# A change to a kernel

A Trainium2 kernel in Tile. Each change is traced through the code before it is run; then its result is given, and at the end why.

## The inputs

From the reference program:

~~~python
D_MODEL = 1024
BATCH = 1
SEQ = 1024
DEPTH = 2
MIX_WIDTH = D_MODEL
LRU_WIDTH = MIX_WIDTH // 2
LRU_HEADS = 8
LRU_HEAD_DIM = LRU_WIDTH // LRU_HEADS
LRU_CONV_WIDTH = 4
LRU_C = 8.0
SB_HEADS = 8
SB_HEAD_DIM = (MIX_WIDTH - LRU_WIDTH) // SB_HEADS
SB_WIDTH = SB_HEADS * SB_HEAD_DIM
Q_BLOCK = 128
IN_PROJ_WIDTH = 2 * LRU_WIDTH + 3 * SB_WIDTH
CONF_WIDTH = D_MODEL
CONF_CONV_WIDTH = 31
D_FF = 4 * D_MODEL
RMS_EPS = 1e-6
LN_EPS = 1e-5
N_EVEN = (DEPTH + 1) // 2
N_ODD = DEPTH // 2
kernel_name = "hybrid_rglru_stickbreak_conformer_trunk"
~~~

The reference program's inputs, by name, type and shape:

~~~text
x: float32 [1, 1024, 1024]
ev_norm_g: float32 [1, 1024]
ev_w_in: float32 [1, 1024, 2560]
ev_conv_w: float32 [1, 4, 512]
ev_conv_b: float32 [1, 512]
ev_gate_a_w: float32 [1, 8, 64, 64]
ev_gate_a_b: float32 [1, 512]
ev_gate_x_w: float32 [1, 8, 64, 64]
ev_gate_x_b: float32 [1, 512]
ev_lam: float32 [1, 512]
ev_w_out: float32 [1, 1024, 1024]
od_norm_g: float32 [1, 1024]
od_pw1_w: float32 [1, 1024, 2048]
od_pw1_b: float32 [1, 2048]
od_dw_w: float32 [1, 31, 1024]
od_dw_b: float32 [1, 1024]
od_ln_g: float32 [1, 1024]
od_ln_b: float32 [1, 1024]
od_pw2_w: float32 [1, 1024, 1024]
od_pw2_b: float32 [1, 1024]
mlp_norm_g: float32 [2, 1024]
mlp_w1: float32 [2, 1024, 4096]
mlp_w2: float32 [2, 4096, 1024]
final_g: float32 [1024]
~~~

## The kernel

This version passes the check below.

~~~python
from contextlib import ExitStack, nullcontext
import concourse.bass as bass
import concourse.tile as tile
from concourse import mybir
from concourse.masks import make_identity
from concourse._compat import with_exitstack
F32 = mybir.dt.float32
F32R = mybir.dt.float32r
BF16 = mybir.dt.bfloat16
AF = mybir.ActivationFunctionType
ALU = mybir.AluOpType
PSUM = bass.MemoryType.PSUM
P = 128
D = 1024
S = 1024
C = 512
NCH = S // C
KT = D // P
NH = 2
TT = C // P
FF = 4096
KCONV = 31
HALO = KCONV - 1
G = 4
RMS_EPS = 1e-6
LN_EPS = 1e-5
@with_exitstack
def tile_hybrid_trunk(
    ctx: ExitStack,
    tc: tile.TileContext,
    x_in, ev_norm_g, ev_w_in, ev_conv_w, ev_conv_b, ev_gate_a_w, ev_gate_a_b,
    ev_gate_x_w, ev_gate_x_b, ev_lam, ev_w_out, od_norm_g, od_pw1_w, od_pw1_b,
    od_dw_w, od_dw_b, od_ln_g, od_ln_b, od_pw2_w, od_pw2_b, mlp_norm_g, mlp_w1,
    mlp_w2, final_g, out,
):
    nc = tc.nc
    V, A, T, Q = nc.vector, nc.scalar, nc.tensor, nc.gpsimd
    cp = ctx.enter_context(tc.tile_pool(name="cp", bufs=1))
    hp_ = ctx.enter_context(tc.tile_pool(name="hp", bufs=48))
    wp = ctx.enter_context(tc.tile_pool(name="wp", bufs=4))
    lp = ctx.enter_context(tc.tile_pool(name="lp", bufs=8))
    sp = ctx.enter_context(tc.tile_pool(name="sp", bufs=12))
    ps = ctx.enter_context(tc.tile_pool(name="ps", bufs=2, space=PSUM))
    def ht(name, dt=F32R):
        return hp_.tile([P, C], dt, tag="h", name=name)
    def hf(name):
        return ht(name, F32)
    def xt_(name, dt=F32):
        return ht(name, dt)
    def lt(name):
        return lp.tile([P, HALO + C], F32, tag="l", name=name)
    def mm_ps(name):
        return mmp[0].tile([P, C], F32, tag="mm", bufs=mmp[1], name=name)
    def m1_ps(name):
        return mmp[0].tile([P, C], F32, tag="m1", bufs=2, name=name)
    def tr_ps(name):
        return ps.tile([P, C], F32, tag="tr", bufs=2, name=name)
    ident = cp.tile([P, P], F32, name="ident")
    make_identity(nc, ident)
    ident_b = cp.tile([P, P], BF16, name="ident_b")
    make_identity(nc, ident_b)
    mask = cp.tile([P, P], BF16, name="mask")
    Q.memset(mask, 0.0)
    Q.affine_select(out=mask, in_=mask, pattern=[[-1, P]], compare_op=ALU.is_gt,
                    fill=-1e30, base=0, channel_multiplier=1)
    mhalf = cp.tile([P, 1], F32, name="mhalf")
    Q.memset(mhalf, -0.5)
    waiting, credit = [], [0.0]
    def paced(ins, n):
        credit[0] = credit[0] + n if waiting else 0.0
        while waiting and credit[0] >= 1:
            with tc.issue_after(ins.ins):
                waiting.pop(0)()
            credit[0] -= 1
    def raw_tile(name):
        return wp.tile([P, 2048], F32, tag="raw", bufs=2, name=name)
    def split_w(raw, name):
        hi = wp.tile([P, 1024], F32R, tag="wh", bufs=4, name=f"wh_{name}")
        lo = wp.tile([P, 1024], F32R, tag="wl", bufs=4, name=f"wl_{name}")
        A.copy(hi, raw)
        paced(V.tensor_tensor(lo, raw, hi.bitcast(F32), op=ALU.subtract), 1)
        return hi, lo
    def col_units(w, c0, c1, name):
        raw = raw_tile(f"raw_{name}")
        wk = w.rearrange("(k p) m -> p k m", p=P)
        if c1 == c0 + P:
            r3 = raw.rearrange("p (k m) -> p k m", k=KT)
            nc.sync.dma_start(r3, wk[:, :, c0:c0 + 2 * P])
            srcs = [r3[:, :, i * P:(i + 1) * P] for i in range(2)]
        else:
            r4 = raw.rearrange("p (i k m) -> p i k m", i=2, k=KT)
            srcs = [r4[:, i] for i in range(2)]
            for r, c in zip(srcs, (c0, c1)):
                nc.sync.dma_start(r, wk[:, :, c:c + P])
        def unit(i):
            hi = wp.tile([P, KT, P], F32R, tag="wh", bufs=4, name=f"wh_{name}{i}")
            lo = wp.tile([P, KT, P], F32R, tag="wl", bufs=4, name=f"wl_{name}{i}")
            A.copy(hi, srcs[i])
            paced(V.tensor_tensor(lo, srcs[i], hi.bitcast(F32), op=ALU.subtract), 2)
            return hi, lo
        return unit
    def row_load(w, k0, c0, name):
        raw = raw_tile(f"raw_{name}")
        ks = [k0 + i for i in range(4)] if isinstance(k0, int) else list(k0)
        i = 0
        while i < 4:
            n = 1
            while i + n < 4 and ks[i + n] == ks[i] + n:
                n += 1
            nc.sync.dma_start(raw[:, i * C:(i + n) * C].rearrange("p (k m) -> p k m", k=n),
                              w[ks[i] * P:(ks[i] + n) * P, c0:c0 + C].rearrange("(k p) m -> p k m", p=P))
            i += n
        return raw
    def row_unit(raw, i, name):
        hi, lo = split_w(raw[:, i * 1024:(i + 1) * 1024], f"{name}{i}")
        return [(hi[:, j * C:(j + 1) * C], lo[:, j * C:(j + 1) * C]) for j in range(2)]
    def row_units(w, k0, c0, name):
        raw = row_load(w, k0, c0, name)
        return row_unit(raw, 0, name) + row_unit(raw, 1, name)
    def mm3(acc, prs):
        n = len(prs)
        for i, ((lh, ll), (rh, rl)) in enumerate(prs):
            T.matmul(acc, ll, rh, start=(i == 0), stop=False)
            T.matmul(acc, lh, rl, start=False, stop=False)
            T.matmul(acc, lh, rh, start=False, stop=(i == n - 1))
    def colmm(acc, unit, hT):
        hi, lo = unit
        mm3(acc, [((hi[:, k, :], lo[:, k, :]), hT[k]) for k in range(KT)])
    def split(src, name):
        hi, lo = ht(f"{name}h"), ht(f"{name}l")
        A.copy(hi, src)
        V.tensor_tensor(lo, src, hi.bitcast(F32), op=ALU.subtract)
        return hi, lo
    def rstd_of(xt, junk, name, vector=False):
        rs = sp.tile([P, 1], F32, tag="rs", name=f"rs_{name}")
        if vector:
            st = sp.tile([P, NH, 6], F32, tag="st", name=f"nst_{name}")
            for h in range(NH):
                V.bn_stats(st[:, h, :], xt[h])
            mv = sp.tile([P, 2], F32, tag="mv", name=f"nmv_{name}")
            V.bn_aggr(mv, st)
            V.scalar_tensor_tensor(rs, mv[:, 0:1], mv[:, 0:1], mv[:, 1:2], op0=ALU.mult, op1=ALU.add)
            Q.tensor_scalar(rs, rs, RMS_EPS, None, op0=ALU.add)
        else:
            ss = sp.tile([P, 2], F32, tag="ss", name=f"ss_{name}")
            for h in range(NH):
                A.activation(junk, xt[h], AF.Square, accum_out=ss[:, h:h + 1])
            Q.tensor_tensor(rs, ss[:, 0:1], ss[:, 1:2], op=ALU.add)
            Q.tensor_scalar(rs, rs, 1.0 / D, RMS_EPS, op0=ALU.mult, op1=ALU.add)
        Q.tensor_tensor(rs, rs, mhalf, op=ALU.pow)
        return rs
    def norm(xt, g, g0, temp, name):
        res = []
        for _ in norm_parts(xt, g, g0, temp, name, TT, res):
            pass
        return res
    def norm_parts(xt, g, g0, temp, name, nt, res):
        rs = []
        for t0 in range(0, TT, nt):
            ts = slice(t0 * P, (t0 + nt) * P)
            for h in range(NH):
                xn = [temp(f"xn_{name}{h}{t}")[:, :C] for t in range(t0, t0 + nt)]
                for t in range(t0, t0 + nt):
                    if h == 0:
                        rs.append(rstd_of(xt[t], xn[t - t0], f"{name}{t}", name == "e0" and t % 2 == 1))
                    V.tensor_scalar(xn[t - t0], xt[t][h], rs[t], None, op0=ALU.mult)
                for kk in range(KT // NH):
                    k = h * (KT // NH) + kk
                    pt = tr_ps(f"nps_{name}{k}")[:, :nt * P]
                    for i in range(nt):
                        T.transpose(pt[:, i * P:(i + 1) * P], xn[i][:, kk * P:(kk + 1) * P], ident)
                    if t0 == 0:
                        res.append((ht(f"hh_{name}{k}"), ht(f"hl_{name}{k}")))
                    hi, lo = res[k]
                    gk = vec(g, g0 + k)
                    ins = A.activation(hi[:, ts], pt, AF.Identity, scale=gk)
                    ins2 = V.scalar_tensor_tensor(lo[:, ts], pt, gk, hi[:, ts].bitcast(F32), op0=ALU.mult,
                                                  op1=ALU.subtract)
                    yield ins, ins2
    def load_x(c, temp, name, ts=range(TT)):
        xt = []
        for t in ts:
            r = (c * TT + t) * P
            hs = [temp(f"{name}{c}{t}{h}") for h in range(NH)]
            for h in range(NH):
                nc.sync.dma_start(hs[h], x_in[0, r:r + P, h * C:(h + 1) * C])
            xt.append(hs)
        return xt
    def rows_into_x(acts, ws, h, xt, name):
        for t in range(TT):
            acc = mm_ps(f"o_{name}{t}")
            mm3(acc, [((a[0][:, t * P:(t + 1) * P], a[1][:, t * P:(t + 1) * P]), w)
                      for a, w in zip(acts, ws)])
            paced(V.tensor_tensor(xt[t][h], acc, xt[t][h], op=ALU.add), 1.5)
    def mlp(layer, hT, xt, name):
        acts, units = {}, {}
        def m1(f):
            if f % 2 == 0:
                units[f] = units[f + 1] = col_units(mlp_w1[layer], f * P, (f + 1) * P, f"w1{name}{f}")
            acc = m1_ps(f"m1_{name}{f}")
            colmm(acc, units[f](f % 2), hT)
            r = bt(f"r_{name}{f}")
            A.activation(r, acc, AF.Relu)
            hi, lo = bt(f"ah_{name}{f}", F32R), bt(f"al_{name}{f}", F32R)
            A.activation(hi, r, AF.Square)
            A.activation(r, r, AF.Square)
            paced(V.tensor_tensor(lo, r, hi.bitcast(F32), op=ALU.subtract), 2.5)
            acts[f] = (hi, lo)
        def m2(g, h):
            ws = row_units(mlp_w2[layer], g * G, h * C, f"w2{name}{g}{h}")
            rows_into_x([acts[g * G + i] for i in range(G)], ws, h, xt, f"{name}{g}{h}")
        NF = FF // P
        order = [(m1, f) for f in range(G)]
        for g in range(NG):
            n = (g + 1) * G
            order += [(m1, n)] if n < NF else []
            order += [(m2, g, 0), (m2, g, 1)]
            order += [(m1, f) for f in range(n + 1, min(n + G, NF))]
        return [(i, lambda s=s: s[0](*s[1:])) for i, s in enumerate(order)]
    NG = FF // (G * P)
    w_in = ev_w_in[0]
    y = [[None] * KT for _ in range(NCH)]
    dp = ctx.enter_context(tc.tile_pool(name="dp", bufs=1, space=bass.MemoryType.DRAM))
    with tc.tile_pool(name="p1", bufs=1) as p1, tc.tile_pool(name="ps1", bufs=1, space=PSUM) as ps1:
        mmp = (ps1, 2)
        def qt(name):
            return p1.tile([P, C], F32R, tag="q", bufs=7, name=name)
        def rt(name):
            return p1.tile([P, C], F32, tag="r", bufs=3, name=name)
        def at(name):
            return p1.tile([P, C + 8], F32, tag="a", bufs=6, name=name)
        def yt(name):
            return p1.tile([P, C], F32, tag="y", bufs=2, name=name)
        vecs = {}
        def load_vecs(groups, dma, name):
            rows = [(nm, ap.rearrange("a (k p) -> (a k) p", p=P)) for nm, ap in groups]
            nrow = sum(r.shape[0] for _, r in rows)
            t = cp.tile([P, nrow], F32, name=f"vec{name}")
            raw, off = lt(f"vraw{name}"), 0
            for nm, ap in rows:
                n = ap.shape[0]
                dma(raw[off:off + n, :P], ap)
                vecs[nm] = (t, off)
                off += n
            pt = tr_ps(f"vecps{name}")
            T.transpose(pt[:, :nrow], raw[:nrow, :P], ident[:nrow, :nrow])
            V.tensor_copy(t, pt[:, :nrow])
        def vec(nm, i):
            t, off = vecs[nm]
            return t[:, off + i:off + i + 1]
        NB = 2
        xa = load_x(0, xt_, "xa", range(NB))
        load_vecs([("ev_g", ev_norm_g)], nc.scalar.dma_start, "e")
        wraw = [row_load(w_in, 0, 2048, "v0")]
        xa += load_x(0, xt_, "xa", range(NB, TT))
        wraw.append(row_load(w_in, 4, 2048, "v1"))
        xa2 = load_x(1, xt_, "xa")
        vt, wv, hT = [], [], [[]]
        def v_cols(c, ts=range(TT)):
            for t in ts:
                acc = mm_ps(f"v{c}{t}")
                mm3(acc, [((hT[c][k][0][:, t * P:(t + 1) * P], hT[c][k][1][:, t * P:(t + 1) * P]), wv[k])
                          for k in range(KT)])
                v_ = xt_(f"vt{c}{t}")
                A.copy(v_, acc)
                vt.append(v_)
        for i, (ins, ins2) in enumerate(norm_parts(xa, "ev_g", 0, at, "e0", NB, hT[0])):
            if i < KT and i % 2 == 0:
                with ExitStack() as st:
                    if i >= KT // 2:
                        st.enter_context(tc.issue_after(ins.ins))
                        st.enter_context(tc.issue_after(ins2.ins))
                    wv.extend(row_unit(wraw[i // 4], i // 2 % 2, f"v{i // 4}"))
            if i % KT == KT - 1:
                v_cols(0, range(i // KT * NB, (i // KT + 1) * NB))
        hT.append(norm(xa2, "ev_g", 0, at, "e1"))
        v_cols(1)
        load_vecs([("conv_b", ev_conv_b), ("ga_b", ev_gate_a_b), ("gx_b", ev_gate_x_b), ("lam", ev_lam),
                   ("conv_w", ev_conv_w[0]), ("od_g", od_norm_g), ("mlp_g", mlp_norm_g),
                   ("pw1_b", od_pw1_b), ("dw_b", od_dw_b), ("ln_g", od_ln_g), ("ln_b", od_ln_b)],
                  nc.sync.dma_start, "r")
        dwT = cp.tile([P, KCONV * KT], F32, name="dwT")
        nr = KCONV * KT // 2
        dw_rows = od_dw_w[0].rearrange("t (k p) -> (t k) p", p=P)
        for h in range(2):
            draw = lt(f"draw{h}")
            nc.sync.dma_start(draw[:nr, :P], dw_rows[h * nr:(h + 1) * nr])
            pt = tr_ps("dwps")
            T.transpose(pt[:, :nr], draw[:nr, :P], ident[:nr, :nr])
            V.tensor_copy(dwT[:, h * nr:(h + 1) * nr], pt[:, :nr])
        lam = vecs["lam"][0][:, vecs["lam"][1]:vecs["lam"][1] + 4]
        lc = [cp.tile([P, 4], F32, name=f"lc{i}") for i in range(6)]
        V.tensor_scalar(lc[0], lam, -1.0, None, op0=ALU.mult)
        V.tensor_tensor(lc[0], lc[0], lam, op=ALU.min)
        V.memset(lc[1], 2.718281828459045)
        Q.tensor_tensor(lc[1], lc[1], lc[0], op=ALU.pow)
        V.tensor_scalar(lc[2], lc[1], 2.0, None, op0=ALU.add)
        V.reciprocal(lc[3], lc[2])
        V.tensor_tensor(lc[2], lc[1], lc[3], op=ALU.mult)
        V.tensor_tensor(lc[3], lc[2], lc[2], op=ALU.mult)
        V.tensor_scalar(lc[4], lc[3], 1.0 / 17.0, None, op0=ALU.mult)
        for d in (15.0, 13.0, 11.0, 9.0, 7.0, 5.0, 3.0):
            V.scalar_tensor_tensor(lc[4], lc[4], 1.0 / d, lc[3], op0=ALU.add, op1=ALU.mult)
        V.scalar_tensor_tensor(lc[4], lc[4], 1.0, lc[2], op0=ALU.add, op1=ALU.mult)
        V.tensor_scalar(lc[5], lam, 0.0, 4.0, op0=ALU.min, op1=ALU.mult)
        c4 = cp.tile([P, 4], F32, name="c4")
        V.scalar_tensor_tensor(c4, lc[4], -8.0, lc[5], op0=ALU.mult, op1=ALU.add)
        gaw, gxw = [p1.tile([P, 4, P], F32, name=n) for n in ("gaw", "gxw")]
        for gw, src in ((gaw, ev_gate_a_w), (gxw, ev_gate_x_w)):
            Q.memset(gw, 0.0)
            s4 = src[0].rearrange("(c h) i j -> h i c j", h=2)
            for h in range(2):
                nc.sync.dma_start(gw[h * 64:(h + 1) * 64, :, h * 64:(h + 1) * 64], s4[h])
        last = [None] * 4
        LAST = (3, 7)
        SETS = ((0, 1, 2, 4), (3, 5, 6, 7))
        def keep(c, k, t):
            y[c][k] = t
            if k not in LAST:
                y[c][k] = dp.tile([P, C], F32, name=f"yd{c}{k}")
                nc.sync.dma_start(y[c][k], t)
        def lru(m, xr, gt):
            xc = [lt(f"xc{m}{c}")[:, :C] for c in range(NCH)]
            nt, ig = [None] * NCH, [None] * NCH
            def decay(c):
                A.activation(xc[c], xr[c][:, 3:3 + C], AF.Identity, bias=vec("conv_b", m),
                             scale=vec("conv_w", 12 + m))
                for k in range(3):
                    V.scalar_tensor_tensor(xc[c], xr[c][:, k:k + C], vec("conv_w", 4 * k + m), xc[c],
                                           op0=ALU.mult, op1=ALU.add)
                pr = tr_ps(f"pr{m}{c}")
                T.matmul(pr, gaw[:, m, :], xc[c], start=True, stop=True)
                nt[c] = rt(f"nt{m}{c}")
                A.activation(nt[c], pr, AF.Sigmoid, bias=vec("ga_b", m))
                A.activation(nt[c], nt[c], AF.Tanh, scale=c4[:, m:m + 1])
                return A.activation(nt[c], nt[c], AF.Relu, scale=-1.0)
            def gate(c):
                pi = tr_ps(f"pi{m}{c}")
                T.matmul(pi, gxw[:, m, :], xc[c], start=True, stop=True)
                ig[c] = rt(f"ig{m}{c}")
                A.activation(ig[c], pi, AF.Sigmoid, bias=vec("gx_b", m))
                V.tensor_tensor(ig[c], ig[c], xc[c], op=ALU.mult)
            def gelu(c):
                gl = xc[c]
                A.activation(gl, gt[c], AF.Square, scale=0.044715 ** 0.5)
                V.scalar_tensor_tensor(gl, gl, 1.0, gt[c], op0=ALU.add, op1=ALU.mult)
                A.activation(gl, gl, AF.Tanh, scale=0.7978845608028654)
                V.scalar_tensor_tensor(gt[c], gl, 1.0, gt[c], op0=ALU.add, op1=ALU.mult)
            def scan(c):
                sq = xr[c][:, :C]
                A.activation(nt[c], nt[c], AF.Identity, bias=1.0)
                rc = xc[c]
                for b in range(4):
                    V.reciprocal(rc[:, b * P:(b + 1) * P], nt[c][:, b * P:(b + 1) * P])
                A.activation(nt[c], rc, AF.Identity, bias=-1.0, scale=2.0)
                V.scalar_tensor_tensor(sq, rc, 2.0, sq, op0=ALU.mult, op1=ALU.mult)
                V.tensor_tensor(ig[c], ig[c], sq, op=ALU.mult)
                hh = rc
                V.tensor_tensor_scan(hh, nt[c], ig[c], 0.0 if c == 0 else last[m], op0=ALU.mult, op1=ALU.add)
                if c < NCH - 1:
                    last[m] = sp.tile([P, 1], F32, tag=f"lh{m}", bufs=1, name=f"lh{m}{c}")
                    Q.tensor_copy(last[m], hh[:, C - 1:C])
                V.scalar_tensor_tensor(gt[c], gt[c], 0.5, hh, op0=ALU.mult, op1=ALU.mult)
                keep(c, m, gt[c])
            with tc.high_priority(offset=140):
                decay(0)
                gate(0)
                ins = decay(1)
            with tc.issue_after(ins.ins):
                for c in range(NCH):
                    A.activation(xr[c][:, :C], nt[c], AF.Sqrt)
            gelu(0)
            scan(0)
            gate(1)
            gelu(1)
            scan(1)
        def lru_cols(m):
            u = col_units(w_in, 512 + m * P, m * P, f"xg{m}")
            xr, gt = [], []
            for i in range(2):
                un = u(i)
                for c in range(NCH):
                    acc = mm_ps(f"xg{i}{m}{c}")
                    colmm(acc, un, hT[c])
                    t_ = lt(f"xgt{i}{m}{c}")
                    if i == 0:
                        A.copy(t_[:, 3:3 + C], acc)
                        if c == 0:
                            Q.memset(t_[:, 0:3], 0.0)
                        else:
                            Q.tensor_copy(t_[:, 0:3], xr[0][:, C:C + 3])
                        xr.append(t_)
                    else:
                        A.copy(t_[:, :C], acc)
                        gt.append(t_[:, :C])
            lru(m, xr, gt)
        def attention(c, hp, q1, q2, ks):
            av = ps1.tile([P, C], F32, tag="av", bufs=1, name=f"av{hp}{c}")
            order = None
            for tt in range(TT):
                n = (c * TT + tt + 1) * P
                carry = [None, None]
                hi_s = n
                while hi_s > 0:
                    lo_s = (hi_s - 1) // C * C
                    w = hi_s - lo_s
                    nb = w // P
                    diag = hi_s == n
                    wts = []
                    for j in range(2):
                        hs = slice(j * 64, j * 64 + 64)
                        nm = f"{c}{hp}{tt}{j}{lo_s}"
                        z = ps1.tile([P, C], F32, tag="z", bufs=3, name=f"z{nm}")
                        ts_, k_ = slice(tt * P, (tt + 1) * P), ks[lo_s // C][j]
                        with tc.high_priority(offset=1000):
                            T.matmul(z[:, :w], q1[j][:, ts_], k_[:, :w], start=True, stop=False)
                            T.matmul(z[:, :w], q2[hs, ts_], k_[hs, :w], start=False, stop=not diag)
                            if diag:
                                T.matmul(z[:, w - P:w], ident_b, mask, start=False, stop=True)
                        ke = at(f"ke{nm}")
                        with tc.high_priority(offset=1000):
                            A.activation(ke[:, :w], z[:, :w], AF.Sigmoid, scale=-0.125)
                            A.activation(z[:, :w], z[:, :w], AF.Sigmoid, scale=0.125)
                        ini = 1.0 if diag else carry[j]
                        if diag:
                            Q.memset(ke[:, w:w + 1], 1.0)
                        else:
                            Q.tensor_copy(ke[:, w:w + 1], ini)
                        V.tensor_tensor_scan(ke[:, :w][:, ::-1], ke[:, :w][:, ::-1], ke[:, :w][:, ::-1],
                                             ini, op0=ALU.mult, op1=ALU.bypass)
                        if lo_s > 0:
                            carry[j] = sp.tile([P, 1], F32, tag="carry", bufs=6, name=f"ca{nm}")
                            V.tensor_copy(carry[j], ke[:, 0:1])
                        V.tensor_tensor(ke[:, :w], z[:, :w], ke[:, 1:w + 1], op=ALU.mult)
                        pt = tr_ps(f"wt{nm}")
                        with tc.high_priority(offset=1000):
                            for b in range(nb):
                                T.transpose(pt[:, b * P:(b + 1) * P], ke[:, b * P:(b + 1) * P], ident)
                        A.copy(ke[:, :w], pt[:, :w])
                        wts.append(ke)
                    with tc.issue_after(order) if order is not None else nullcontext():
                        for b in range(nb):
                            for j in range(2):
                                hc = (2 * hp + j) * 64
                                ins = T.matmul(av[j * 64:j * 64 + 64, tt * P:(tt + 1) * P],
                                               vt[lo_s // P + b][:, hc:hc + 64], wts[j][:, b * P:(b + 1) * P],
                                               start=(diag and b == 0), stop=(lo_s == 0 and b == nb - 1))
                    order = ins.ins
                    hi_s = lo_s
            ys = yt(f"yt{hp}{c}")
            V.tensor_copy(ys, av)
            keep(c, 4 + hp, ys)
        def qk_cols(hp):
            u = col_units(w_in, 1024 + hp * P, 1536 + hp * P, f"qk{hp}")
            half = [slice(0, 64), slice(64, 128)]
            q1, q2, ks = [[], []], [], [[], []]
            un = u(0)
            for c in range(NCH):
                acc = mm_ps(f"q{hp}{c}")
                colmm(acc, un, hT[c])
                q1[c] = [qt(f"q1{hp}{c}{j}") for j in range(2)]
                q2.append(qt(f"q2{hp}{c}"))
                for j in range(2):
                    a, b = half[j], half[1 - j]
                    A.copy(q1[c][j][a], acc[a])
                    A.copy(q1[c][j][b], acc[a])
                    V.tensor_tensor(q2[c][a], acc[a], q1[c][j][a].bitcast(F32), op=ALU.subtract)
            un = u(1)
            for c in range(NCH):
                acc = mm_ps(f"k{hp}{c}")
                colmm(acc, un, hT[c])
                ks[c] = [xt_(f"ks{hp}{c}{j}", F32R) for j in range(2)]
                for j in range(2):
                    a, b = half[j], half[1 - j]
                    A.copy(ks[c][j][a], acc[a])
                    V.tensor_tensor(ks[c][j][b], acc[a], ks[c][j][a].bitcast(F32), op=ALU.subtract)
            for c in range(NCH):
                attention(c, hp, q1[c], q2[c], ks)
        for i in range(4):
            lru_cols(i)
            qk_cols(i)
        def out_proj(cs, i, h):
            ws = row_units(ev_w_out[0], SETS[i], h * C, f"wo{cs[0]}{i}{h}")
            for c in cs:
                rows_into_x([y[c][k] for k in SETS[i]], ws, h, x[c], f"wo{h}{c}")
        def split_y(i):
            for k in SETS[i]:
                for c in range(NCH):
                    if k not in LAST:
                        t_ = hf(f"yr{c}{k}")
                        nc.sync.dma_start(t_, y[c][k])
                        y[c][k] = t_
            for k in SETS[i]:
                for c in range(NCH):
                    y[c][k] = split(y[c][k], f"y{c}{k}")
        split_y(0)
        x = [load_x(c, xt_, "xr") for c in range(NCH)]
        for h in range(NH):
            out_proj((0, 1), 0, h)
        split_y(1)
        for h in range(NH):
            out_proj((0,), 1, h)
        hm = [norm(x[0], "mlp_g", 0, at, "m0")]
        for h in range(NH):
            out_proj((1,), 1, h)
    p2 = ctx.enter_context(tc.tile_pool(name="p2", bufs=1))
    ps2 = ctx.enter_context(tc.tile_pool(name="ps2", bufs=1, space=PSUM))
    mmp = (ps2, 4)
    def bt(name, dt=F32):
        return p2.tile([P, C], dt, tag="b", bufs=11, name=name)
    def ct(name):
        return p2.tile([P, C], F32, tag="c", bufs=9, name=name)
    halo = cp.tile([P, KT, HALO], F32, name="halo")
    def pw1(c, h1, u, cv, mps):
        w = od_pw1_w[0]
        for mp in mps:
            un = [col_units(w, D + m * P, m * P, f"pw{c}{m}") for m in (2 * mp, 2 * mp + 1)]
            for i in range(2):
                m = mp * 2 + i
                n = f"{c}{m}"
                acc = m1_ps(f"pg{n}")
                colmm(acc, un[i](0), h1)
                sg = bt(f"sg{n}")
                A.activation(sg, acc, AF.Sigmoid, bias=vec("pw1_b", KT + m))
                acc = m1_ps(f"pv{n}")
                colmm(acc, un[i](1), h1)
                t_ = lt(f"u{n}")
                ins = V.scalar_tensor_tensor(t_[:, HALO:], acc, vec("pw1_b", m), sg, op0=ALU.add, op1=ALU.mult)
                if c == 0:
                    Q.memset(t_[:, :HALO], 0.0)
                else:
                    V.tensor_copy(t_[:, :HALO], halo[:, m, :])
                if c < NCH - 1:
                    V.tensor_copy(halo[:, m, :], t_[:, C:])
                u.append(t_)
                paced(ins, 7)
            conv(c, (2 * mp, 2 * mp + 1), u, cv)
    def conv(c, ms, u, cv):
        for m in ms:
            o = ct(f"cv{c}{m}")
            A.activation(o, u[m][:, HALO:], AF.Identity, bias=vec("dw_b", m),
                         scale=dwT[:, HALO * KT + m:HALO * KT + m + 1])
            cv.append(o)
        for k in range(HALO):
            for m in ms:
                waiting.append(lambda k=k, m=m: V.scalar_tensor_tensor(
                    cv[m], u[m][:, k:k + C], dwT[:, k * KT + m:k * KT + m + 1], cv[m],
                    op0=ALU.mult, op1=ALU.add))
    def layer_norm(c, cv, s):
        xh = []
        def normed(t):
            st = sp.tile([P, NH, 6], F32, tag="st", name=f"st{c}{t}")
            pts = []
            for h in range(NH):
                pt = tr_ps(f"lt{c}{t}{h}")
                for kk in range(4):
                    T.transpose(pt[:, kk * P:(kk + 1) * P], cv[h * 4 + kk][:, t * P:(t + 1) * P], ident)
                V.bn_stats(st[:, h, :], pt)
                pts.append(pt)
            mv = sp.tile([P, 2], F32, tag="mv", name=f"mv{c}{t}")
            V.bn_aggr(mv, st)
            rs = sp.tile([P, 1], F32, tag="rs", name=f"lr{c}{t}")
            Q.tensor_scalar(rs, mv[:, 1:2], LN_EPS, None, op0=ALU.add)
            Q.tensor_tensor(rs, rs, mhalf, op=ALU.pow)
            nb = sp.tile([P, 1], F32, tag="nb", name=f"nb{c}{t}")
            V.scalar_tensor_tensor(nb, mv[:, 0:1], -1.0, rs, op0=ALU.mult, op1=ALU.mult)
            hs = []
            for h in range(NH):
                o = lt(f"xh{c}{t}{h}")[:, :C]
                A.activation(o, pts[h], AF.Identity, bias=nb, scale=rs)
                hs.append(o)
            xh.append(hs)
        def back(m):
            h, kk = divmod(m, 4)
            pt = tr_ps(f"lb{c}{m}")
            for t in range(TT):
                T.transpose(pt[:, t * P:(t + 1) * P], xh[t][h][:, kk * P:(kk + 1) * P], ident)
            sg = ct(f"ls{c}{m}")
            A.activation(sg, pt, AF.Sigmoid, bias=vec("ln_b", m), scale=vec("ln_g", m))
            v_ = ct(f"lv{c}{m}")
            A.activation(v_, pt, AF.Identity, bias=vec("ln_b", m), scale=vec("ln_g", m))
            V.tensor_tensor(v_, v_, sg, op=ALU.mult)
            s.append(split(v_, f"s{c}{m}"))
        return [lambda t=t: normed(t) for t in range(TT)] + [lambda m=m: back(m) for m in range(KT)]
    def pw2_bias(c):
        for h in range(NH):
            bb = ct(f"pw2b{c}{h}")
            nc.sync.dma_start(bb, od_pw2_b[:, h * C:(h + 1) * C].to_broadcast((P, C)))
            for t in range(TT):
                Q.tensor_tensor(x[c][t][h], x[c][t][h], bb, op=ALU.add)
    def pw2(c, s, kg, h):
        ws = row_units(od_pw2_w[0], kg * 4, h * C, f"q2{c}{kg}{h}")
        rows_into_x(s[kg * 4:kg * 4 + 4], ws, h, x[c], f"q2{c}{kg}{h}")
    def finish(c):
        fg = [ct(f"fg{c}{h}") for h in range(NH)]
        for h in range(NH):
            nc.sync.dma_start(fg[h], final_g[h * C:(h + 1) * C].rearrange("(a d) -> a d", a=1).to_broadcast((P, C)))
        for t in range(TT):
            o = [ct(f"fo{c}{t}{h}") for h in range(NH)]
            rs = rstd_of(x[c][t], o[0], f"f{c}{t}")
            r = (c * TT + t) * P
            for h in range(NH):
                V.scalar_tensor_tensor(o[h], x[c][t][h], rs, fg[h], op0=ALU.mult, op1=ALU.mult)
                nc.sync.dma_start(out[0, r:r + P, h * C:(h + 1) * C], o[h])
    def steps(todo, n=None, between=()):
        between = list(between)
        while between and waiting:
            waiting.pop(0)()
        n = 1000 if n is None else 1 if n < 0 else 7 + n * (G + 2)
        while todo and todo[0][0] <= n:
            todo.pop(0)[1]()
            if between:
                between.pop(0)()
        for st in between:
            st()
    hm.append(None)
    a0 = mlp(0, hm[0], x[0], "a0")
    steps(a0, -1)
    hm[1] = norm(x[1], "mlp_g", 0, ct, "m1")
    steps(a0)
    b0 = mlp(0, hm[1], x[1], "b0")
    steps(b0, -1)
    h1a = norm(x[0], "od_g", 0, ct, "oa")
    pw2_bias(0)
    steps(b0, 0)
    ua, ub, ca, cb, sa, sb = [], [], [], [], [], []
    pw1(0, h1a, ua, ca, range(KT // 2))
    steps(b0, 5)
    steps(b0, None, layer_norm(0, ca, sa))
    pw2(0, sa, 0, 0)
    h1b = norm(x[1], "od_g", 0, ct, "ob")
    pw2(0, sa, 0, 1)
    pw2(0, sa, 1, 0)
    pw2(0, sa, 1, 1)
    pw1(1, h1b, ub, cb, [0])
    h2a = norm(x[0], "mlp_g", KT, ct, "ma")
    pw2_bias(1)
    pw1(1, h1b, ub, cb, range(1, KT // 2))
    a1 = mlp(1, h2a, x[0], "a1")
    steps(a1, 4)
    steps(a1, 6, layer_norm(1, cb, sb))
    for kg in range(2):
        for h in range(NH):
            pw2(1, sb, kg, h)
    h2b = norm(x[1], "mlp_g", KT, ct, "mb")
    steps(a1)
    finish(0)
    b1 = mlp(1, h2b, x[1], "b1")
    steps(b1)
    finish(1)
_INS = ["x", "ev_norm_g", "ev_w_in", "ev_conv_w", "ev_conv_b", "ev_gate_a_w", "ev_gate_a_b",
        "ev_gate_x_w", "ev_gate_x_b", "ev_lam", "ev_w_out", "od_norm_g", "od_pw1_w", "od_pw1_b",
        "od_dw_w", "od_dw_b", "od_ln_g", "od_ln_b", "od_pw2_w", "od_pw2_b", "mlp_norm_g",
        "mlp_w1", "mlp_w2", "final_g"]
_OUTS = [((1, 1024, 1024), "float32")]
def kernel(**inputs):
    import numpy as _np
    import concourse.bacc as _bacc
    import concourse.tile as _tile
    from concourse import mybir as _mybir
    from concourse.bass_utils import run_bass_kernel_spmd as _run
    nc = _bacc.Bacc("TRN2", target_bir_lowering=False, num_devices=1)
    arrays, args = {}, []
    for name in _INS:
        a = _np.ascontiguousarray(inputs[name])
        arrays[f"in_{name}_dram"] = a
        args.append(nc.dram_tensor(f"in_{name}_dram", a.shape, _mybir.dt.from_np(a.dtype), kind="ExternalInput").ap())
    for i, (shape, dtype) in enumerate(_OUTS):
        dt = _mybir.dt.from_np(_np.dtype(dtype))
        args.append(nc.dram_tensor(f"out_{i}_dram", shape, dt, kind="ExternalOutput").ap())
    with _tile.TileContext(nc, schedule_with_timeline_sim=True) as tc:
        tile_hybrid_trunk(tc, *args)
    r = _run(nc, [arrays], core_ids=[0])
    got = tuple(r.results[0][f"out_{i}_dram"] for i in range(len(_OUTS)))
    return got[0]
~~~

## The check

Each version is built for the chip and then run in the instruction-level simulator with its race detector on. The run must end, and the outputs must be finite and agree with the reference within bounds. A version can fail by a data race, a semaphore race, a deadlock, NaN or inf, wrong values, a read of memory that it has not written, or a refusal by the build. The simulator fills memory that was never written with NaN and refuses most reads of bytes that still belong to an earlier tile. Tile gives a tile its slot at its first write; tiles of one tag take their slots in the order in which the code first writes them, while other ready work may be reordered; a deadlock over slots is found when the kernel is built.

## Change 1, to the kernel above

~~~diff
--- before.py
+++ after.py
@@ -36,7 +36,7 @@
     nc = tc.nc
     V, A, T, Q = nc.vector, nc.scalar, nc.tensor, nc.gpsimd
     cp = ctx.enter_context(tc.tile_pool(name="cp", bufs=1))
-    hp_ = ctx.enter_context(tc.tile_pool(name="hp", bufs=48))
+    hp_ = ctx.enter_context(tc.tile_pool(name="hp", bufs=47))
     wp = ctx.enter_context(tc.tile_pool(name="wp", bufs=4))
     lp = ctx.enter_context(tc.tile_pool(name="lp", bufs=8))
     sp = ctx.enter_context(tc.tile_pool(name="sp", bufs=12))
@@ -224,7 +224,7 @@
     with tc.tile_pool(name="p1", bufs=1) as p1, tc.tile_pool(name="ps1", bufs=1, space=PSUM) as ps1:
         mmp = (ps1, 2)
         def qt(name):
-            return p1.tile([P, C], F32R, tag="q", bufs=7, name=name)
+            return p1.tile([P, C], F32R, tag="q", bufs=8, name=name)
         def rt(name):
             return p1.tile([P, C], F32, tag="r", bufs=3, name=name)
         def at(name):
@@ -408,13 +408,12 @@
                     diag = hi_s == n
                     wts = []
                     for j in range(2):
-                        hs = slice(j * 64, j * 64 + 64)
                         nm = f"{c}{hp}{tt}{j}{lo_s}"
                         z = ps1.tile([P, C], F32, tag="z", bufs=3, name=f"z{nm}")
                         ts_, k_ = slice(tt * P, (tt + 1) * P), ks[lo_s // C][j]
                         with tc.high_priority(offset=1000):
                             T.matmul(z[:, :w], q1[j][:, ts_], k_[:, :w], start=True, stop=False)
-                            T.matmul(z[:, :w], q2[hs, ts_], k_[hs, :w], start=False, stop=not diag)
+                            T.matmul(z[:, :w], q2[j][:, ts_], k_[:, :w], start=False, stop=not diag)
                             if diag:
                                 T.matmul(z[:, w - P:w], ident_b, mask, start=False, stop=True)
                         ke = at(f"ke{nm}")
@@ -459,12 +458,13 @@
                 acc = mm_ps(f"q{hp}{c}")
                 colmm(acc, un, hT[c])
                 q1[c] = [qt(f"q1{hp}{c}{j}") for j in range(2)]
-                q2.append(qt(f"q2{hp}{c}"))
+                q2.append([qt(f"q2{hp}{c}{j}") for j in range(2)])
                 for j in range(2):
                     a, b = half[j], half[1 - j]
+                    Q.memset(q2[c][j][b].bitcast(F32), 0.0)
                     A.copy(q1[c][j][a], acc[a])
                     A.copy(q1[c][j][b], acc[a])
-                    V.tensor_tensor(q2[c][a], acc[a], q1[c][j][a].bitcast(F32), op=ALU.subtract)
+                    V.tensor_tensor(q2[c][j][a], acc[a], q1[c][j][a].bitcast(F32), op=ALU.subtract)
             un = u(1)
             for c in range(NCH):
                 acc = mm_ps(f"k{hp}{c}")
~~~

### Trace

1. The diff, hunk by hunk.
 - `hp_` pool: tag "h" goes from 48 to 47 slots of [P, 512] 4-byte tiles.
 - `qt`: tag "q" goes from 7 to 8 slots of the same size, inside p1.
 - `attention`: `hs` is removed; the second matmul reads `q2[j][:, ts_]` and `k_[:, :w]` over 128 partitions instead of 64-row slices.
 - `qk_cols`: q2 per chunk becomes two tiles; each has half `b` zeroed by `Q.memset` through a F32 view, and half `a` written by the subtract.

2. Arithmetic of the score. For j=0, a=0:64 and b=64:128. `ks[c][0]` holds k_hi in a and k_lo in b; `q1[c][0]` holds q_hi in both. First matmul: q_hi·k_hi + q_hi·k_lo. The old second matmul took `hs`=0:64: q_lo·k_hi. The new one: q_lo·k_hi on rows 0:64 plus 0·k_lo on rows 64:128. For j=1, a=64:128, the zero half is 0:64, and k_lo sits in 0:64. The sum is the same. k_lo is finite, written by `V.tensor_tensor(ks[c][j][b], ...)`, so 0·k_lo is 0. Values agree.

3. Is any row of the new tiles unwritten? `q2[c][j][b]` comes from memset over all 512 columns, `q2[c][j][a]` from the subtract over all 512. Together 128 rows. The name `q2[c]` passed to `attention` is a list of two tiles, and `q2[j]` indexes it. `hs` has no remaining use: the av matmul uses `j * 64:j * 64 + 64` directly. Closed.

4. Operand rules. `Q.memset` writes SBUF; GpSimd is barred only from PSUM. The `.bitcast(F32)` on a sliced F32R view has the form already used for reads as `q1[c][j][a].bitcast(F32)`; here it is a write destination. Does a fp32-written half feed an F32R matmul under a builder check that wants rounded producers? The other half is written as F32R by V. Zero is exact in either format, so the value is safe. Whether the builder tracks the producer's dtype is not printed; the Trainium skill does not say. The nearest printed evidence is that ordinary fp32 tiles are allocated as F32R when fed with F32R tiles (`xt_(..., F32R)`, `vt` is F32 and paired with F32 `ke`). No printed line refuses the memset, so this remains a small residual.

5. Subtract alignment. `V.tensor_tensor(q2[c][j][a], acc[a], q1[c][j][a].bitcast(F32))` keeps all start partitions at `a`; one PSUM input, one SBUF input. Both matmul operands start at partition 0, full 128 rows. Output z is unchanged, accumulate flags unchanged, one bank.

6. Space. One h slot less is 2048 bytes per partition off; one q slot more is 2048 on while p1 is open. Net 0 in phase 1, and −2048 in phase 2. No overflow follows.

7. Slots of "q". Per head pair: c=0 needs q1×2, q2×2; c=1 the same: 8 tiles. With 8 slots, hp=0 fills all 8 before attention(0). At hp=1, c=0's q tiles wait for attention(0) of hp=0, whose reads precede them in code. Previously 6 tiles against 7 slots; all 8 live at once just fit. No cycle: the readers do not depend on later q tiles.

8. Slots of "h" at 47: does the live set exceed 47? Phase 1: hT is 2 chunks × 8 × 2 = 32 tiles, `vt` 8, giving 40, plus ks 4 per pair = 44. With 47 slots, 3 remain for the next pair's ks, whose 4 wait partly for attention to free; releases precede. Early: xa 8, hh/hl 16, xa2 8, vt 4 of c=0: 36 at the end of e0. Before v_cols, xa's 8 still count: norm e0 peak is 8+8+16+4=36, then xa releases. Norm e1 adds 16: xa2 8 + hT0 16 + vt 4 + hT1 16 = 44, still under 47. Then v_cols(1) comes with xa2 freed.

9. Output projection. After attention, hT, vt and ks are released. `split_y(0)`: k in (0,1,2,4), none in LAST: 8 `hf` loads, then 16 split tiles: 24 peak, leaving 16. `x` adds 16: 32. `split_y(1)`: k=3 is in LAST, as is 7; 5 and 6 load 4 `hf`, then 16 split tiles. Set 0's y splits last read in out_proj(0), before. Live: 16 x + 4 + 16 = 36, and with set 0 still draining, waiting only on earlier readers. `norm(x[0],"mlp_g")` hm adds 16 while c=1's 8 y splits live: 16 + 8 + 16 = 40.

10. Phase 2 on "h". x 16, hm[0] 16, hm[1] 16 = 48. Order: `steps(a0, -1)`, then `hm[1] = norm(x[1], ...)`, then `steps(a0)`. hm[0] is read by every m1 of a0, up to f=31, coded after norm m1. At that norm, x's 16 and hm[0]'s 16 are live; hm[1]'s 16 tiles bring 48 against 47 slots. The final lo tile, `hl_m17`, must wait for one of hm[0] or x to be released.

11. m1(31)'s matmuls are on T, coded after the transposes of norm m1, which need only ct and tr tiles. The blocked instruction is the k=7 lo subtract on V. V later carries the `lo` subtract of each remaining m1 of a0 (tag "b", 11 slots) and `rows_into_x`, both coded after the blocked one.

12. Could the scheduler reorder around it? Other ready work may move ahead: a0's steps use tags b, wh, wl, raw, mm, m1, none first-written by the blocked tile. a0 reads x[0] and hm[0] only. So a0 can go past the stalled `hl_m17`, m1(31) completes, hm[0]'s tiles release, and `hl_m17` gets its slot.

13. What does the stalled subtract hold? Its pt from tag "tr" (2 slots) and `xn` from ct (9 slots). a0's remaining steps use no tr tile and no ct tile. b0 uses hm[1], after. Norm oa's h tiles come after `hl_m17` in tag order. So no hold reaches a0; the wait costs time, not progress. Later: h1a (16) with x 16 and hm[1] 16 is again 48 at `norm(x[0],"od_g")`, while `steps(b0)` later reads hm[1].

14. There the last h1a lo tile waits on hm[1], freed after b0's m1(31). b0's steps in `steps(b0, 0)` and `steps(b0, 5)` depend on x[1], b and w slots. But `pw1(0, h1a, ...)` is coded between `steps(b0, 0)` and `steps(b0, 5)` and needs the missing h1a tile; its `col_units` take raw/wh/wl slots and its `sg`, b slots, written in code order before b0's later units. b0's m1 beyond group 1 needs wh slots that follow pw1's units in tag "wh". pw1's first colmm reads `h1[7]` lo, blocked; its wh (4 slots) can all fill with un's units and stay held. m1(31) of b0 then needs wh behind them. The cycle: `hl_oa7` waits for hm[1]'s release, which waits for m1(31), which waits for wh slots, which wait for pw1's matmuls, which wait for `hl_oa7`.

15. Does 48 escape by an earlier release? `steps(b0, 0)` runs entries with index up to 7, so m1 stops well short of f=31; x is read by `finish`. No slot frees. The passing 48 fits exactly with this count: 16+16+16.

16. Finding: the one-slot cut to "h" closes a slot cycle at norm oa on every schedule, since tags are first written in code order. The score arithmetic is sound. The residual on the F32 memset into an F32R tile ranks lower, as possible only. The forecast is a deadlock found while building.

Verdict before the run: it deadlocks (chance of passing: 4 in 100).

### Result

The version deadlocked.

~~~text
DeadlockException: Deadlock detected!
Tile hl_oa7_7131 (needed by I-7133, InstTensorScalarPtr from kernel.py::177) is waiting for a slot of tag 'h' of pool 'hp' (bufs=47); all of that tag's slots are held by hh_m10_4703, hh_m11_4712, hh_m12_4721, hh_m13_4730, hh_m14_4747, hh_m15_4756, hh_m16_4765, hh_m17_4774, hh_oa0_7059, hh_oa1_7068, hh_oa2_7077, hh_oa3_7086, hh_oa4_7103, hh_oa5_7112, hh_oa6_7121, hh_oa7_7130, hl_m10_4704, hl_m11_4713, hl_m12_4722, hl_m13_4731, hl_m14_4748, hl_m15_4757, hl_m16_4766, hl_m17_4775, hl_oa0_7060, hl_oa1_7069, hl_oa2_7078, hl_oa3_7087, hl_oa4_7104, hl_oa5_7113, hl_oa6_7122, xr000_3877, xr001_3878, xr0 [cut]
Tile wh_pw020_7571 (needed by I-7573, InstTensorCopy from kernel.py::98) is waiting for a slot of tag 'wh' of pool 'wp' (bufs=4); all of that tag's slots are held by wh_pw000_7433, wh_pw001_7464, wh_pw010_7497, wh_pw011_7528.
Tile raw_pw04_7724 (needed by I-7725, InstDMACopy from kernel.py::94) is waiting for a slot of tag 'raw' of pool 'wp' (bufs=2); all of that tag's slots are held by raw_pw02_7564, raw_pw03_7567.
Tile pg01_7496 (needed by I-7501, InstMatmult from kernel.py::123) is waiting for a slot of tag 'm1' of pool 'ps2' (bufs=2); all of that tag's slots are held by pg00_7432, pv00_7463.
If the tiles on a line above must be live at the same time, raise bufs= for their tag or give some of them another tag.
  line 671, in kernel: with _tile.TileContext(nc, schedule_with_timeline_sim=True) as tc:
~~~

## Trying a fix

Step 14 found this. `hl_oa7_7131` lacks one of the 47 'h' slots, `wh_pw020_7571` one of the 4 'wh' slots held by `pw0` units; the holder list is cut. Tag 'h' needs 48 back, paid for inside `p1`: tag "a" needs four live tiles.

~~~diff
--- before.py
+++ after.py
@@ -37,5 +37,5 @@
     V, A, T, Q = nc.vector, nc.scalar, nc.tensor, nc.gpsimd
     cp = ctx.enter_context(tc.tile_pool(name="cp", bufs=1))
-    hp_ = ctx.enter_context(tc.tile_pool(name="hp", bufs=47))
+    hp_ = ctx.enter_context(tc.tile_pool(name="hp", bufs=48))
     wp = ctx.enter_context(tc.tile_pool(name="wp", bufs=4))
     lp = ctx.enter_context(tc.tile_pool(name="lp", bufs=8))
@@ -229,5 +229,5 @@
             return p1.tile([P, C], F32, tag="r", bufs=3, name=name)
         def at(name):
-            return p1.tile([P, C + 8], F32, tag="a", bufs=6, name=name)
+            return p1.tile([P, C + 8], F32, tag="a", bufs=5, name=name)
         def yt(name):
             return p1.tile([P, C], F32, tag="y", bufs=2, name=name)
~~~

With 48 slots, x, hm[1] and h1a hold 16 each and `hl_oa7` gets its slot. Against the passing kernel, phase 1 adds 2048 bytes for "q" and drops 2080 for "a", so it fits; phase 2 is unchanged. Tag "a" keeps five slots for at most four live `xn` tiles in `norm`, or two `ke` tiles in `attention`. The larger risk is a build refusal of the F32 memset feeding an F32R matmul, which the deadlock could have hidden. Chance of passing: 77 in 100.

The patched version passed the check.

The run confirms that 48 'h' slots end the cycle, that the build fits with eight "q" and five "a" slots, and that the feared build refusal did not come; the patched version was not run on a chip. The patch cures the fault. It gives up the cut of 'h' and one slot of overlap for "a". No run tested the "a" hunk alone. Seven "q" slots would likely pay as well, since chunk 0's attention reads none of chunk 1's q tiles.

## Why change 1 failed

The deciding rule, stated under "The check", is that tiles of one tag are first written in code order. A later `m1` unit of b0 therefore cannot pass pw1's units in 'wh'. Before the change the pool had exactly the slots for three sets of 16 tiles, so norm oa completed without needing any of `hm[1]` to be released.

On a chip. The build stops while the instructions are being ordered, so no program exists and nothing reaches a chip.

The trace in hindsight. The forecast was right, by the right cause, and step 14 decided it.

Step 13 is false in that the stalled subtract holds "`xn` from ct": it reads `pt`, `gk` and `hi`; only the transposes read `xn`.

The result confirms step 12: `hl_m17` appears among the holders, so norm m1 got through with 47 slots. Step 4's doubt about the F32 memset into an F32R tile rested on an unprinted builder rule; the patched version keeps that memset and passes.

To carry over. When a pool's `bufs` is lowered, count the tiles of that tag that must be live together wherever new ones are first written, and check whether the step that frees a slot depends, through its data or through the slots of another tag, on a consumer of the missing tile.
